# A change to a kernel

A Trainium2 kernel in raw Bass. Each change is traced through the code before it is run; then its result is given, and at the end why.

## The inputs

From the reference program:

~~~python
D_MODEL = 1024
BATCH = 1
SEQ = 256
DEPTH = 2
N_A = DEPTH // 2
N_B = DEPTH - N_A
N_DENSE = (DEPTH + 1) // 2
N_MOE = DEPTH // 2
GLA_HEADS = 4
GLA_DK = D_MODEL // 2 // GLA_HEADS
GLA_DV = D_MODEL // GLA_HEADS
GLA_QK = GLA_HEADS * GLA_DK
GLA_V = GLA_HEADS * GLA_DV
GLA_GATE_RANK = 16
GLA_GATE_NORM = 16.0
GLA_CHUNK = 64
GLA_IN = 2 * GLA_QK + GLA_V + GLA_GATE_RANK + GLA_V
SB_HEADS = 8
SB_HEAD_DIM = D_MODEL // SB_HEADS
SB_BLOCK = 128
FFN_DIM = 2816
N_EXPERTS = 8
TOP_K = 2
EXPERT_DIM = 3584
RMS_EPS = 1e-6
HEAD_DIM = 64
A_HEADS = 16
A_WIDTH = A_HEADS * HEAD_DIM
DILATED_PAIRS = ((128, 1), (512, 4), (2048, 16))
B_HEADS = D_MODEL // (2 * HEAD_DIM)
B_QK_WIDTH = 2 * B_HEADS * HEAD_DIM
B_V_DIM = 2 * HEAD_DIM
B_WIDTH = B_HEADS * B_V_DIM
IN_WIDTHS = (A_WIDTH, A_WIDTH, A_WIDTH, A_WIDTH,
             B_QK_WIDTH, B_QK_WIDTH, B_WIDTH, B_WIDTH,
             D_MODEL, D_MODEL)
IN_TOTAL = sum(IN_WIDTHS)
ROPE_THETA = 500000.0
ROPE_DIM = HEAD_DIM // 4
def setup_inputs(seed=0):
    out = dict(first_inputs(seed))
    for name, value in second_inputs(seed + 1).items():
        if name != "x":
            out[name + "_2"] = value
    return out
def setup_inputs(seed=0):
    import zlib
    import numpy as np
    out = dict(_drawn_inputs(seed))
    spreads = {}
    factors = {'norm_w_2': 3.996, 'lambda_k1_2': 3.127, 'subln_w_2': 8.0}
    for name, (base, spread) in spreads.items():
        noise = np.random.default_rng([zlib.crc32(name.encode()), seed]).standard_normal(out[name].shape)
        drawn = base * np.exp(spread * noise) if base else spread * noise
        out[name] = jnp.asarray(drawn.astype(out[name].dtype))
    for name, factor in factors.items():
        out[name] = (out[name] * factor).astype(out[name].dtype)
    return out
~~~

## The kernel

This version passes the check below. Parts that the changes do not touch are left out, as marked.

~~~python
import math
from contextlib import ExitStack, nullcontext
import concourse.bass as bass
from concourse import mybir
F32 = mybir.dt.float32
F32R = mybir.dt.float32r
I32 = mybir.dt.int32
ALU = mybir.AluOpType
ACT = mybir.ActivationFunctionType
AX = mybir.AxisListType.X
P = 128
D = 1024
S = 256
TT = S // P
# ... lines 15 to 23 left out
N_EXPERTS, EXPERT_DIM = 8, 3584
N_PAIRS = N_EXPERTS // 2
FC = 256
FFN_STEPS = FFN_DIM // FC
MOE_STEPS = EXPERT_DIM // FC
CAP = P
# ... lines 30 to 36 stand in the diff
NEG = -1e30
SLOT = 4 * 512
SPLIT = 3
LINE = 512
FIRST, SECOND = slice(0, SLOT // 2), slice(SLOT // 2, SLOT)
RING, RING_WIDE = 2, 4
MOE_RING = 9
# ... lines 44 to 49 left out
_CONST = [("ident", P), ("gains", N_GAINS), ("glamask", P), ("later", P), ("ones", P), ("sbmask", 384), ("upto", P), ("slots", 2 * P),
          ("causal", 384), ("dilneg", 384), ("cos", 16), ("sin", 16), ("before", 64), ("count_on", 16), ("row_at", 5), ("rank_at", 8), ("rank_key", 8), ("expert", 8), ("limit", 8)]
# ... lines 52 to 56 left out
def room(ctx, nc, name, shape, dt=F32):
    tensor = ctx.enter_context(nc.sbuf_tensor(name, shape, dt))
    rest = -(-(-math.prod(shape[1:]) // 8) * 32) % LINE
    if rest:
        ctx.enter_context(nc.sbuf_tensor(name + "_rest", [P, rest // 4], F32))
    return tensor
class Sem:
    def __init__(self, nc, ctx, name):
        self.sem = ctx.enter_context(nc.semaphore(name))
        self.base = 0
    def at(self, n):
        return self.base + n
    def close(self, n):
        self.base += n
class Sems:
    def __init__(self, K, names):
        self.of = {}
        for n in names:
            shared = names[n] if isinstance(names, dict) else n
            if shared not in K.sems:
                K.sems[shared] = Sem(K.nc, K.ctx, shared)
            self.of[n] = K.sems[shared]
    def __getitem__(self, name):
        return self.of[name].sem
    def at(self, name, n):
        return self.of[name].at(n)
    def close(self, **counts):
        for name, n in counts.items():
            self.of[name].close(n)
class Stream:
    def __init__(self, nc, ctx, prefix, high, low):
        self.nc, self.ctx, self.prefix, self.high, self.low = nc, ctx, prefix, high, low
        self.rounded = ctx.enter_context(nc.semaphore(prefix + "rounded"))
        self.split = ctx.enter_context(nc.semaphore(prefix + "split"))
# ... lines 91 to 94 left out
        self.landed = {}
# ... lines 96 to 132 left out
    def issue(self, sync, splits=None, upto=None):
        splits = self.ahead() if splits is None else splits
        while self.issued < (upto or len(self.tiles)) and self.parts[self.issued][1] <= splits:
            parts, need = self.parts.pop(self.issued)
            if need:
                sync.wait_ge(self.split, self.splits(need))
# ... lines 139 to 141 left out
    def round_tile(self, act, place, memory, landed, value, before, first_half=None):
        if first_half is not None:
            act.wait_ge(first_half, 16)
        else:
            act.wait_ge(landed, value)
        if before is not None:
            act.wait_ge(self.used, before)
        self.nc.scalar.activation(self.high[:, place, FIRST], memory[:, FIRST], ACT.Copy).then_inc(self.rounded_first, 1)
        if first_half is not None:
            act.wait_ge(landed, value)
        self.nc.scalar.activation(self.high[:, place, SECOND], memory[:, SECOND], ACT.Copy).then_inc(self.rounded, 1)
    def rest_of_tile(self, dve, place, memory, rounded):
# ... lines 154 to 157 left out
        self.nc.vector.tensor_tensor(self.low[:, place, SECOND], memory[:, SECOND], self.high[:, place, SECOND].bitcast(F32),
                                     ALU.subtract).then_inc(self.split, 1)
# ... lines 160 to 177 left out
def build(nc, I, out, stop=None, cap=CAP):
    with ExitStack() as ctx:
        K = Core()
        K.nc, K.I, K.ctx, K.cap = nc, I, ctx, cap
        K.block = ctx.enter_context(nc.Block())
        def sb(name, shape, dt=F32):
            return room(ctx, nc, name, shape, dt)
        K.h = sb("h", [P, TT, D])
        K.xT = (sb("xT_high", [P, KC, S], F32R), sb("xT_low", [P, KC, S], F32R))
        K.xn = sb("xn", [P, TT, D])
        K.ring = sb("ring", [P, RING, SLOT])
        high, low = sb("w_high", [P, SPLIT, SLOT], F32R), sb("w_low", [P, SPLIT, SLOT], F32R)
        K.consts = sb("consts_sb", [P, N_CONST])
        K.stat, K.sums, K.sums2 = sb("stat", [P, 4, TT]), sb("sums", [P, 2, TT]), sb("sums_again", [P, 2, TT])
        K.rstd, K.rstd1 = sb("rstd", [P, TT]), sb("rstd_first", [P, TT])
        K.bank = [ctx.enter_context(nc.psum_tensor(f"bank{i}", [P, 512], F32)) for i in range(8)]
        K.W = Stream(nc, ctx, "w_", high, low)
        K.s_x00, K.s_x01, K.s_half, K.s_x1, K.s_ident, K.s_consts, K.s_out = (ctx.enter_context(nc.semaphore(n)) for n in ("x_loaded_00", "x_loaded_01", "first_half_landed", "x_loaded_1", "ident_loaded", "consts_loaded", "out_stored"))
        K.mm, K.evac_act, K.evac_dve = (Sem(nc, ctx, n) for n in ("matmul", "evac_act", "evac_dve"))
        K.norm = {n: Sem(nc, ctx, n) for n in ("sumsq", "var", "std", "rstd", "xT_psum", "xT_high", "xT_low", "rowed", "sumsq2", "chain_norm", "std2",
                                               "h_scaled", "scaled_first", "scaled")}
        K.norm["chain"] = K.norm["chain_norm"]
        K.wr = tuple(sb("route_w_" + n, [P, KC, N_EXPERTS], F32R) for n in ("high", "low"))
        K.s_wr_high, K.s_wr_low = (ctx.enter_context(nc.semaphore("route_w_" + n)) for n in ("rounded", "rest"))
        K.gains_twice = sb("gains_twice", [P, KC])
        K.s_twice = ctx.enter_context(nc.semaphore("gains_twice"))
        K.w_router = sb("w_router", [P, KC, N_EXPERTS])
        K.s_router = ctx.enter_context(nc.semaphore("moe_router_loaded"))
        K.s_rows = ctx.enter_context(nc.semaphore("rows_loaded"))
        K.s_rowed = ctx.enter_context(nc.semaphore("rows_times_norm"))
        K.row_of_norm, K.row_last = sb("row_of_norm", [P, D]), sb("row_last", [P, D])
        K.lam_in = sb("lam_in", [P, 2, 4, B_HD])
        K.sems = {}
        for n in (
# ... lines 212 to 214 left out
            K.sems[n] = Sem(nc, ctx, n)
        K.hy = K.sems
        K.const = lambda name: K.consts[:, C_AT[name][0]:C_AT[name][0] + C_AT[name][1]]
        K.ident = K.const("ident")
        K.gains = K.const("gains")
        K.slots = [(i, K.ring[:, i, :]) for i in range(RING)]
        before_hybrid = ctx.enter_context(ExitStack())
        wide = room(before_hybrid, nc, "ring_wide", [P, RING_WIDE - RING, SLOT], F32)
        K.slots_wide = K.slots + [(RING + i, wide[:, i, :]) for i in range(RING_WIDE - RING)]
        K.put = nc.dram_tensor("expert_rows", (TT * S, D), F32).ap()
        K.s_put = ctx.enter_context(nc.semaphore("rows_put"))
# ... lines 226 to 254 left out
def load_rows(K, sync):
# ... lines 256 to 259 left out
    sync.dma_start(K.w_router[:], K.I["moe_w_router"][0].rearrange("(k p) n -> p k n", p=P)).then_inc(K.s_router, 16)
# ... lines 261 to 307 left out
def plan_proj(K, name, n, slots, head=False, given=0):
    at = list(range(K.W.taken, K.W.taken + given))
# ... lines 310 to 318 left out
    I, wide = K.I, K.slots_wide
    K.t_gla = plan_proj(K, "gla_in_tiles", 6, wide, True)
    K.t_gla_out = plan_proj(K, "gla_out_tiles", 2, wide, True)
    K.t_ffn = {u: K.W.plan(wide, tile_parts(I["ffn_tiles"][i])) for i, u in enumerate(step_order(FFN_STEPS))}
    K.t_sb = [K.W.plan(wide, tile_parts(I["sb_in_tiles"][2 * SB_BLOCKS[j][0] + half])) for j, half in tile_order(6, True)]
    K.t_sb_out = plan_proj(K, "sb_out_tiles", 2, wide, True)
    K.W.slot, K.t_moe = 0, len(K.W.tiles)
# ... lines 326 to 328 left out
    for sem, n in waits:
# ... lines 330 to 333 left out
class Turn:
    def __init__(self, K, targets, banks, ready, second=None):
        self.K, self.targets, self.banks, self.ready, self.nt = K, targets, banks, ready, len(targets)
        self.second = second
        self.base = {}
        for name, n in (("sumsq", 4), ("var", 1), ("std", 1), ("rstd", 1), ("xT_psum", 4), ("xT_high", 8 * self.nt), ("xT_low", 8 * self.nt)):
            sem = K.norm[name]
            self.base[name] = sem.base
            sem.close(n)
    def wait(self, eng, name, n):
        eng.wait_ge(self.K.norm[name].sem, self.base[name] + n)
    def part(self, n, j, t, pair=1):
# ... lines 346 to 355 left out
        K = self.K
# ... lines 357 to 366 left out
        K = self.K
        for j, (_, dst) in enumerate(self.targets):
# ... lines 369 to 379 left out
        K = self.K
# ... lines 381 to 391 left out
    def squares(self, act, n, scratch=None):
        K = self.K
        for t in range(TT):
            act.wait_ge(*self.ready(n, t))
            cols = slice(512 * n, 512 * (n + 1))
            K.nc.scalar.activation(K.xn[:, t, cols] if scratch is None else scratch[t][:], K.h[:, t, cols], ACT.Square, accum_out=K.sums[:, n, t:t + 1]).then_inc(K.norm["sumsq"].sem, 1)
# ... lines 398 to 405 left out
        self.K.nc.vector.scalar_tensor_tensor(out=self.K.stat[:, 0, :], in0=self.K.sums[:, 0, :], scalar=EPS * D, in1=self.K.sums[:, 1, :],
                                              op0=ALU.add, op1=ALU.add).then_inc(self.K.norm["var"].sem, 1)
# ... lines 408 to 413 left out
class LastNorm(Turn):
    def __init__(self, K, ready, row):
        self.row = row
        Turn.__init__(self, K, [], (), ready)
        for name, n in (("rowed", 3), ("scaled_first", 2), ("scaled", 2)):
            sem = K.norm[name]
            self.base[name] = sem.base
    def times_row(self, dve, n, ts=range(TT)):
        K = self.K
# ... lines 423 to 430 left out
        K = self.K
# ... lines 432 to 436 left out
        K = self.K
        self.wait(dve, "rowed", 2)
        K.nc.vector.tensor_scalar(K.h[:, 1, 0:512], K.h[:, 1, 0:512], K.rstd[:, 1:2], None, ALU.mult).then_inc(K.norm["scaled"].sem, 1)
        K.nc.vector.scalar_tensor_tensor(out=K.h[:, 1, 512:D], in0=K.h[:, 1, 512:D], scalar=K.rstd[:, 1:2], in1=self.row[:, 512:D],
                                         op0=ALU.mult, op1=ALU.mult).then_inc(K.norm["scaled"].sem, 1)
class TurnTwice(Turn):
    def __init__(self, K, targets, banks, ready, row, second):
        Turn.__init__(self, K, targets, banks, ready, second)
        self.row, self.two = row, {}
        for name, n in (("rowed", 4), ("sumsq2", 4), ("chain", 6), ("std2", 1), ("h_scaled", 4)):
            sem = K.norm[name]
            self.base[name] = sem.base
            sem.close(n)
    def times_row(self, dve, n):
        K = self.K
# ... lines 452 to 456 left out
    def squares_again(self, act, n):
        K = self.K
        for t in range(TT):
            self.wait(act, "rowed", 2 * n + t + 1)
            cols = slice(512 * n, 512 * (n + 1))
            K.nc.scalar.activation(K.xn[:, t, cols], K.h[:, t, cols], ACT.Square, accum_out=K.sums2[:, n, t:t + 1]).then_inc(K.norm["sumsq2"].sem, 1)
    def inverse(self, dve):
        K, n = self.K, 0
# ... lines 465 to 480 left out
        K = self.K
# ... lines 482 to 498 left out
        K = self.K
# ... lines 500 to 506 left out
def project(K, blocks, lhs, dst=None, head=None, tail=None, lhs_ready=(), target=lambda j: 0, between=None, begun=0):
    nc, W = K.nc, K.W
# ... lines 509 to 512 left out
    add = dst is None
# ... lines 514 to 595 left out
def added(K):
    base = (K.evac_act.base, K.evac_dve.base)
    return lambda n, t: ((K.evac_dve if t else K.evac_act).sem, base[t] + n + 1)
def block_half(nc, bank, lhs, W, place, t, half, pe, number, turned=None, closed=False):
# ... lines 600 to 608 left out
def transposes(nc, K, bank, srcs, width=P):
# ... lines 610 to 612 left out
def gla(K, head):
    nc, W, B = K.nc, K.W, K.bank
    first, first_out = K.t_gla[0], K.t_gla_out[0]
# ... lines 616 to 618 left out
    with ExitStack() as ctx:
        def sb(name, shape):
            return room(ctx, nc, name, shape, F32)
        def sem(name):
            return K.ctx.enter_context(nc.semaphore(name))
# ... lines 624 to 649 left out
        pair = lambda b: b[:].rearrange("p (h s) -> p h s", h=2)
# ... lines 651 to 668 left out
        with nullcontext(K.block) as block:
# ... lines 670 to 677 left out
            def _(pe):
                def tile_in(tile, t):
                    j, half = order[tile]
                    if j >= 2 and half == 0:
                        evac, base = ((K.evac_act, in_act), (K.evac_dve, in_dve))[t]
# ... lines 683 to 716 left out
                def score(g):
# ... lines 718 to 1037 left out
        ev.close(exp=2, z=1, ln=1, silu=2, values=4, oT_high=4, head_var=2, head_std=2, squared=8, score=2, qk_turned=4, yb=8, out=3,
                 chain=4, chain_b=2, turned=2, pT=2, masked=2, values_out=6, sigmoid=1, merged=4)
    return tail
def ffn(K, head):
    nc, W, B = K.nc, K.W, K.bank
    N, first = FFN_STEPS, W.taken
    W.taken += 3 * N
    number = K.t_ffn
    with ExitStack() as ctx:
# ... lines 1047 to 1055 left out
        with nullcontext(K.block) as block:
# ... lines 1057 to 1149 left out
            def _(dve):
# ... lines 1151 to 1154 left out
                def add(n, t):
# ... lines 1156 to 1159 left out
                    hv = K.h[:, t, n * 512:(n + 1) * 512]
                    nc.vector.tensor_tensor(hv, B[2 * t + n][:], hv, ALU.add).then_inc(f["added"], 1)
# ... lines 1162 to 1190 left out
    f.close(gu=N, silu=2 * N, hid=2 * N, tp=N, high=N, hT=N, down=3, added=4)
    return tail
def stick_breaking(K, head):
    nc, B, W = K.nc, K.bank, K.W
    W3 = 3 * P
    first, first_out = K.t_sb[0], K.t_sb_out[0]
# ... lines 1197 to 1199 left out
    with ExitStack() as ctx:
# ... lines 1201 to 1224 left out
        with nullcontext(K.block) as block:
# ... lines 1226 to 1229 left out
            def _(pe):
                def tile_in(v, t):
                    j, half = order[v]
                    if j >= 2 and half == 0:
                        evac, base = ((K.evac_act, in_act), (K.evac_dve, in_dve))[t]
                        pe.wait_ge(evac.sem, base + j - 1)
# ... lines 1236 to 1255 left out
                def score(i):
# ... lines 1257 to 1262 left out
                    for g in range(2):
                        z, h = B[6 + g], 2 * i + g
                        nc.tensor.matmul(z[:, 0:S], kT[:, h, 0:P], qT[:, h, :], start=True, stop=True)
                        nc.tensor.matmul(z[:, S:W3], kT[:, h, P:S], qT[:, h, P:S], start=True, stop=True).then_inc(e["score"], 1)
# ... lines 1267 to 1345 left out
            def _(act):
# ... lines 1347 to 1420 left out
                act.wait_ge(K.s_router, 16)
# ... lines 1422 to 1426 left out
            def _(dve):
                def tiles(upto):
                    W.prepare(dve, "dve", first + upto)
                def block_out(j):
                    dve.wait_ge(W.used, first + order.index((j, 1)) + 1)
# ... lines 1432 to 1435 left out
                def scaled(i):
                    if i >= 2:
                        dve.wait_ge(e["weights"], e.at("weights", i - 1))
                    for g in range(2):
                        dve.wait_ge(e["score"], e.at("score", 2 * i + g + 1))
# ... lines 1441 to 1462 left out
                def times_row(n, t):
# ... lines 1464 to 1466 left out
                    nc.vector.tensor_tensor(K.xn[:, t, cols], K.h[:, t, cols], K.row_of_norm[:, cols], ALU.mult).then_inc(K.s_rowed, 1)
                def add(j, t):
                    if j and t:
                        dve.wait_ge(W.used, first_out + 4)
# ... lines 1471 to 1536 left out
        e.close(turned=8, q_out=4, k_out=4, score=8, ln=4, exp=4, values=4, weights=4, oT_high=4, out=3)
    return tail
def next_tile(K, u):
    j, half = tile_order(20, True)[u]
    return K.I["hy0_tiles"][2 * j + half]
# ... lines 1542 to 1544 left out
class ExpertSems:
    def __init__(self, nc, ctx, prefix, stream, first, value, scattered_before, put=0, splits=None, free=None, hh_at=None, unsplit=None, memory=None):
        (self.sel, self.gath, self.xh, self.xg, self.silu, self.hid, self.tp, self.hh, self.hT, self.ya, self.yv, self.gps,
         self.gst, self.sc, self.add, self.half) = (
            ctx.enter_context(nc.semaphore(prefix + n)) for n in
# ... lines 1550 to 1554 left out
        self.put = put
# ... lines 1556 to 1558 left out
class Round:
    def __init__(self, few_by=None, lead=0):
        N = MOE_STEPS
# ... lines 1562 to 1569 left out
        self.at = {step: i for i, step in enumerate(self.seq)}
# ... lines 1571 to 1580 left out
def moe(K, head):
    nc, W, B = K.nc, K.W, K.bank
    E, N, PAIRS = N_EXPERTS, MOE_STEPS, N_PAIRS
    STEPS = 2 * N
    order = step_order(STEPS)
    PER = len(order)
    number = {u: i for i, u in enumerate(order)}
# ... lines 1588 to 1594 left out
    with ExitStack() as ctx:
# ... lines 1596 to 1598 left out
        slots = K.slots_wide + [(RING_WIDE + i, extra[:, i, :]) for i in range(MOE_RING - RING_WIDE)]
        first = K.t_moe
        W.slot = RING_WIDE
        rounds = [Round(FEW_BY.get(2 * n), 0 if n else LEAD) for n in range(PAIRS)]
        STATIC = number["guA", LEAD]
        for u in order[RING_WIDE:STATIC]:
            W.plan(slots, tile_parts(expert_tile(K, 0, *u)))
        runs, last_in, previous = list(W.tiles[first:]), {}, []
        for v in range(STATIC, PAIRS * PER + SPLIT):
            name, memory = slots[slot_at(v)]
            W.landed[name] += 16
            runs.append((memory, name, W.landed[name]))
        for v in range(PAIRS * PER + SPLIT):
            previous.append(last_in.get(slot_at(v)))
            last_in[slot_at(v)] = v
        run0 = runs[:PER]
# ... lines 1615 to 1626 left out
        placed = {n: by_place[:, i * TT * E:(i + 1) * TT * E].rearrange("p (t e) -> p t e", t=TT) for i, n in enumerate(("slot_of", "gate", "slot_over"))}
        placed_rows = by_place[:, 3 * TT * E:].rearrange("p (t e c) -> p t e c", t=TT, e=E)
        place_of = ahead[:, 0]
        sel = sb("sel", [P, TT, 2 * P], F32R)
        selT = sb("selT", [P, S], F32R)
        slot_gates = sb("slot_gates", [P, 2])
        chosen = sb("chosen", [P, TT, E])
        count = sb("count", [P, 2, TT, E])
# ... lines 1635 to 1641 stand in the diff
        rows = (sb("rows_high", [P, TT, D], F32R), sb("rows_low", [P, TT, D], F32R))
        xg = K.xT
        sg = sb("silu", [P, 2, FC])
        hid = sb("hidden", [P, 2, FC])
        hT = (sb("hiddenT_high", [P, 2, 2 * P], F32R), sb("hiddenT_low", [P, 2, 2 * P], F32R))
# ... lines 1647 to 1650 left out
        over_tile = lambda n, u: (n + u // PER, u % PER)
        def narrow_tile(n, u):
            n, u = over_tile(n, u)
            return n < PAIRS and rounds[n].narrow(order[u][1])
        split_tiles, last_at, made_splits, made_free = 0, {}, {}, {}
        for n in range(PAIRS + 1):
            for u in range(PER if n < PAIRS else SPLIT):
                at = n * PER + u
                made_splits[n, u] = first + split_tiles + (0 if narrow_tile(n, u) else 1)
# ... lines 1660 to 1663 left out
        wide_steps = [sum(not rounds[i // STEPS].narrow(i % STEPS) for i in range(n)) for n in range(PAIRS * STEPS + 1)]
        G = ExpertSems(nc, K.ctx, "moe_", W, first, lambda u, n: (W.landing[runs[n * PER + u][1]], runs[n * PER + u][2]), lambda m: m > PUT, PUT,
                       splits=lambda n, u: made_splits[over_tile(n, u)], free=lambda n, u: made_free[over_tile(n, u)], hh_at=lambda n, s: wide_steps[n * STEPS + s + 1], unsplit=narrow_tile, memory=lambda n, u: runs[n * PER + u][0])
        is_put = lambda pair: tuple(rounds[pair].place(pair, q) < PUT for q in range(2))
        slot_numbers = K.const("slots")
        first_sel = K.sems["roped"]
        few_gathered, few_ready = K.sems["q_out"], K.sems["k_out"]
        def make_few_sel(dve):
            dve.wait_ge(experts_placed.sem, experts_placed.at(1))
            for t in range(TT):
                ins = nc.vector.tensor_scalar(sel[:, t, P:].rearrange("p (h n) -> p h n", h=2), slot_numbers[:, 0:FEW].unsqueeze(1).broadcast_to([P, 2, FEW]),
                                              placed["slot_of"][:, t, 0:1], None, ALU.is_equal)
            ins.then_inc(first_sel.sem, 1)
# ... lines 1677 to 1687 left out
        def make_sel(dve, G, pair, slot_numbers, slot_of, first=False, r=plain):
            for t in range(TT):
                for q in range(2):
                    to, numbers = sel[:, t, q * P:(q + 1) * P], slot_numbers
                    if q and r.few:
                        to = to.rearrange("p (h n) -> p h n", h=2)
# ... lines 1694 to 1699 left out
        def gather(pe, G, n, turned, by_rows=False, before=plain):
# ... lines 1701 to 1718 left out
            for g, b in enumerate(GATHERED):
                if g == 1 and before.few:
                    pe.wait_ge(G.ya, 2 * before.place(n - 1, 1) + 2)
# ... lines 1722 to 1755 left out
        def scattered(dve, G, m):
            for i, (b, t, half) in enumerate(SCATTERED):
                dve.wait_ge(G.sc, 4 * G.multiplied(m) + i + 1)
                hv = K.h[:, t, half * 512:(half + 1) * 512]
                nc.vector.tensor_tensor(hv, B[b][:], hv, ALU.add).then_inc(G.add, 1)
# ... lines 1761 to 1769 left out
        def pe_run(pe, G, n, pair, first_step, late, put=(False, False), beside={}, r=plain):
# ... lines 1771 to 1798 left out
            def gate_up(s, half):
# ... lines 1800 to 1807 left out
                for k in range(4):
                    kk = 4 * half + k
                    if k % 2 == 0:
                        pe.wait_ge(F.split if k else F.split_first, G.splits(n, at - G.first))
# ... lines 1812 to 1817 left out
            def down(s, halves=(0, 1)):
# ... lines 1819 to 1822 left out
                for half in halves:
                    for f in range(2):
                        if half == 0:
                            pe.wait_ge(F.split if f else F.split_first, G.splits(n, at - G.first))
# ... lines 1827 to 1875 left out
        def act_run(act, G, n, last_tile, late, put=(False, False), beside={}, r=plain):
            def used(kind, s):
                return n * PER + (G.first + number[kind, s] + 1)
            def split(u):
# ... lines 1880 to 1889 left out
            def finished(q):
                m = r.place(n, q)
                act.wait_ge(G.half, m + 1)
                if put[q]:
                    if m >= 2:
                        act.wait_ge(K.s_put, 16 * (m - 1))
                    to, gate_of = K.xn[:, m % 2, :], slot_gates[:, q:q + 1]
                    if r.few and q:
                        act.wait_ge(G.stream.used, used("dn", r.last[q]))
                        nc.scalar.activation(to[:, 0:512], B[3][:], ACT.Copy, scale=gate_of).then_inc(G.ya, 2)
                        return
                    nc.scalar.activation(to[:, 0:512], B[0][:], ACT.Copy, scale=gate_of).then_inc(G.ya, 1)
                    act.wait_ge(G.stream.used, used("dn", r.last[q]))
                    nc.scalar.activation(to[:, 512:], B[1][:], ACT.Copy, scale=gate_of).then_inc(G.ya, 1)
# ... lines 1904 to 1941 left out
        def dve_run(dve, G, n, pair, last_tile, first_step, third_step, late, put=(False, False), rows_in={}, r=plain):
            def split(u):
# ... lines 1944 to 2004 left out
            split(number["dn", STEPS - 1])
        def rows_and_gates(dve):
            def then(ins):
                ins.then_inc(K.sems["chain"].sem, 1)
                K.sems["chain"].close(1)
                dve.wait_ge(K.sems["chain"].sem, K.sems["chain"].base)
            flat = lambda x: x.rearrange("p t e -> p (t e)")
            nc.vector.tensor_copy(row_gate[:, :, :, 1], gate[:, :, 0:E])
            then(nc.vector.tensor_tensor_scan(flat(count[:, 0]), K.const("count_on"), flat(chosen[:]), 0.0, ALU.mult, ALU.add))
            then(nc.vector.tensor_tensor(count[:, 1], count[:, 0], chosen[:], ALU.subtract))
            then(nc.vector.scalar_tensor_tensor(out=count[:, 0], in0=count[:, 1], scalar=float(S), in1=posm[:, :, 0:E], op0=ALU.mult, op1=ALU.subtract))
            for t in range(TT):
                ins = nc.vector.tensor_scalar(row_gate[:, t, :, 0], count[:, 0, t, :], K.const("row_at")[:, t:t + 1], None, ALU.add)
            ins.then_inc(rows_numbered.sem, 1)
        rows_numbered, experts_placed = K.sems["lam_dot"], K.sems["lam_exp"]
        def place_experts(pool):
            def then(ins):
                ins.then_inc(K.sems["chain_b"].sem, 1)
                K.sems["chain_b"].close(1)
                pool.wait_ge(K.sems["chain_b"].sem, K.sems["chain_b"].base)
# ... lines 2025 to 2032 left out
            pool.wait_ge(rows_numbered.sem, rows_numbered.at(1))
            by_places(placed["gate"], gate[:, :, 0:E])
            for c in range(2):
                by_places(placed_rows[:, :, :, c], row_gate[:, :, :, c])
            then(nc.gpsimd.tensor_copy(placed["slot_over"][:, :, 0:E], placed["slot_of"][:, :, 0:E]))
# ... lines 2038 to 2052 stand in the diff
                dve.wait_ge(experts_placed.sem, experts_placed.at(2))
            make_sel(dve, G, pair, slot_numbers[:, 0:P], placed["slot_of"], r=rounds[pair])
        overflows = {}
        W.taken += PER
        with nullcontext(K.block) as block:
            @block.gpsimd
            def _(pool):
                pool.wait_ge(K.s_ident, 80)
                place_experts(pool)
                for m in range(PUT):
                    pool.wait_ge(G.gst, m + 1)
                    pool.wait_ge(G.ya, 2 * m + 2)
                    if m:
                        pool.wait_ge(K.s_put, 16 * m)
# ... lines 2067 to 2072 stand in the diff
                    n, v = divmod(previous[pair * PER + u], PER)
                    memory, name, _ = runs[pair * PER + u]
                    if narrow_tile(n, v):
                        sync.wait_ge(W.used, first + n * PER + v + 1)
                    else:
                        sync.wait_ge(W.split, made_splits[n, v])
                    sync.dma_start(memory, src).then_inc(W.landing[name], 16)
                W.issue(sync, first + STATIC)
                overflows["SP"] = overflowing(K, sync, table)
                placed_expert = [0 if m == 1 else sync.value_load(table[0:1, E + 1 + m:E + 2 + m], min_val=0, max_val=E - 1) for m in range(E)]
                sync.wait_ge(K.s_xn, TT)
                sync.dma_start(K.row_of_norm[:], K.I["final_norm"].partition_broadcast(P)).then_inc(K.s_rows, 16)
# ... lines 2085 to 2101 stand in the diff
                for pair in range(PAIRS):
                    pe_run(pe, G, pair, pair, lambda: None, (lambda: gather(pe, G, pair + 1, pair * STEPS + STEPS - 1, before=rounds[pair])) if pair < PAIRS - 1 else None,
                           put=is_put(pair), beside={} if pair else {LEAD - 1: few_gather}, r=rounds[pair])
                overflows["PE"] = overflowing(K, pe, table)
                scatter(pe, G, E - 1)
# ... lines 2107 to 2109 left out
                for t in range(TT):
                    last = block_half(nc, B[t], K.xT, W, (first + PAIRS * PER) % SPLIT, t, 0, pe, G.splits(PAIRS, 0),
# ... lines 2112 to 2114 left out
            def _(act):
# ... lines 2116 to 2118 left out
                for pair in range(PAIRS):
                    if pair == 1:
                        overflows["ACT"] = overflowing(K, act, table)
                    act_run(act, G, pair, *((PER + SPLIT, lambda: gathered_act(act, G, pair + 1, rounds[pair + 1].few)) if pair < PAIRS - 1 else (PER + 1, None)),
                            put=is_put(pair), beside={} if pair else {LEAD - 1: few_gathered_act}, r=rounds[pair])
                act.wait_ge(K.s_twice, 1)
                tail.act(act, 0)
                round_tile(act, G, PAIRS - 1, PER + 1)
            @block.vector
            def _(dve):
                W.prepare(dve, "dve", first + 1)
                gathered_dve(dve, G, 0)
                W.prepare(dve, "dve", first + SPLIT)
                for pair in range(PAIRS):
                    more = pair < PAIRS - 1
                    if pair == 1:
                        overflows["DVE"] = overflowing(K, dve, table)
# ... lines 2136 to 2142 stand in the diff
                tail.dve(dve, 0)
                rest_of_tile(dve, G, PAIRS - 1, PER + 1)
        first_sel.close(2)
        rows_numbered.close(1)
        experts_placed.close(2)
# ... lines 2148 to 2153 stand in the diff
        for u in range(1, SPLIT):
            W.tiles.append(runs[PAIRS * PER + u])
        W.issued = len(W.tiles)
        W.cursor["act"] = W.cursor["dve"] = W.taken + 2
        for u in range(SPLIT):
            W.last[run0[u][1]] = W.taken + u
        moe_overflow(K, tail, overflows, table, order, number, slots, run0, lambda dve, G, pair: make_sel(dve, G, pair, slot_numbers[:, P:2 * P], placed["slot_over"]),
                     gather, gathered_act, gathered_dve, scatter, scattered, round_tile, rest_of_tile, pe_run, act_run, dve_run)
    return tail
def total(nc, then, out, x):
    part = lambda i, n=1: x[tuple([slice(None)] * (len(x.shape) - 1) + [slice(i, i + n)])]
# ... lines 2165 to 2170 left out
def moe_overflow(K, tail, overflows, table, order, number, slots, run0, make_sel, gather, gathered_act, gathered_dve, scatter, scattered,
                 round_tile, rest_of_tile, pe_run, act_run, dve_run):
    nc, PAIRS, PER = K.nc, N_PAIRS, len(order)
    F = Stream(nc, K.ctx, "over_", K.W.high, K.W.low)
    landed, per_slot = [], {}
    for i, (kind, c) in enumerate(order):
# ... lines 2177 to 2179 left out
        else:
            F.landing[name], F.landed[name] = K.W.landing[name], K.W.landed[name]
        per_slot[name] = per_slot.get(name, 0) + 16
        landed.append(F.landed[name] + per_slot[name])
    finished = K.ctx.enter_context(nc.semaphore("over_finished"))
    left = K.ctx.enter_context(nc.semaphore("over_left"))
    again_landed, again_high, again_low = (K.ctx.enter_context(nc.semaphore("over_again_" + n)) for n in ("landed", "rounded", "split"))
    G = ExpertSems(nc, K.ctx, "over_", F, 0, lambda u, n: (F.landing[run0[u][1]], n * per_slot[run0[u][1]] + landed[u]), lambda m: m % 2,
                   splits=lambda n, u: n * PER + (u + 1), free=lambda n, u: n * PER + (u - SPLIT + 1), hh_at=lambda n, s: n * 2 * MOE_STEPS + s + 1, unsplit=lambda n, u: False, memory=lambda n, u: run0[u][0])
    def each(eng, some, body, after):
        with eng.If(some > 0):
            with eng.Fori(0, PAIRS) as pair:
                more = eng.value_load(table[0:1, bass.ds(pair, 1)], min_val=0, max_val=1)
# ... lines 2193 to 2196 left out
    with nullcontext(K.block) as block:
        @block.sync
        def _(sync):
            def body(pair, n):
                sync.wait_ge(K.W.split, K.W.splits(K.W.taken + 2))
# ... lines 2202 to 2204 left out
                for u, (kind, c) in enumerate(order):
                    if u >= MOE_RING:
                        sync.wait_ge(F.split, n * PER + (u - MOE_RING + 1))
# ... lines 2208 to 2210 left out
            def after():
                for u in range(SPLIT):
                    sync.dma_start(run0[u][0], next_tile(K, u)).then_inc(again_landed, 16)
# ... lines 2214 to 2278 left out
def route(K, posm, gate, ch, table, ahead, place_of, rows, head, choose):
    nc, B, E = K.nc, K.bank, N_EXPERTS
    with ExitStack() as ctx:
# ... lines 2282 to 2291 left out
        s_mm, s_ch, s_d, s_ex, s_high, s_xn, v, K.s_table = (K.ctx.enter_context(nc.semaphore("route_" + n)) for n in
                                         ("matmuls", "chosen", "shifted", "exp", "rows_high", "rows", "chain", "table"))
        K.s_xn = s_xn
        counted, tabled = K.sems["roped_b"], K.sems["chain_b"]
        with nullcontext(K.block) as block:
# ... lines 2297 to 2331 left out
            def _(act):
# ... lines 2333 to 2337 left out
                for t in range(TT):
                    nc.scalar.activation(rows[0][:, t, :], K.xn[:, t, :], ACT.Copy, scale=K.rstd[:, t:t + 1]).then_inc(s_high, 1)
# ... lines 2340 to 2344 left out
            def _(dve):
# ... lines 2346 to 2353 left out
                for t in range(TT):
                    cols = slice(512, D)
                    nc.vector.tensor_tensor(K.xn[:, t, cols], K.h[:, t, cols], K.row_of_norm[:, cols], ALU.mult).then_inc(K.s_rowed, 1)
# ... lines 2357 to 2367 left out
                before = K.const("before").rearrange("p (e f) -> p e f", e=E).unsqueeze(1).broadcast_to([P, TT, E, E])
# ... lines 2369 to 2392 left out
            def _(pool):
# ... lines 2394 to 2401 left out
                before, behind, square = tie[:, 0], tie[:, 1], [P, E, E]
# ... lines 2403 to 2435 left out
    K.t_before_a, K.t_beside_a, K.t_beside_b = blocks[:a], blocks[a:b], blocks[b:]
# ... lines 2437 to 2472 left out
    def close(self):
        for sem in (self.K.mm, self.K.evac_act, self.K.evac_dve):
            sem.close(self.n)
# ... lines 2476 to 2485 left out
def hybrid(K, layer, head):
# ... lines 2487 to 2508 left out
    with ExitStack() as ctx:
# ... lines 2510 to 2537 left out
        def close(**counts):
            for name, n in counts.items():
                E[name].close(n)
# ... lines 2541 to 2556 left out
        def rope_a(dve, v):
            def chain(ins):
                ins.then_inc(E["chain"].sem, 1)
                E["chain"].close(1)
                dve.wait_ge(E["chain"].sem, E["chain"].base)
            if v in ROPE_AT:
                i = ROPE_AT[v]
                dve.wait_ge(K.evac_act.sem, projected_before + 2 * (BEFORE_A.index(i) + 1))
# ... lines 2565 to 2578 left out
        with nullcontext(K.block) as block:
# ... lines 2580 to 2583 left out
            def _(pe):
                def two_scores(h):
# ... lines 2586 to 2591 left out
                    for t, cols in PARTS:
                        for m in range(2):
                            rows = slice(64 * m, 64 * m + 64)
                            last = nc.tensor.matmul(B[SCORE_BANK[m]][:, cols], q[rows, t * P:(t + 1) * P], k[rows, 0:(t + 1) * P], start=True, stop=True)
                            if t:
                                last.then_inc(E["score"].sem, 1)
# ... lines 2598 to 2602 left out
                def values(h):
# ... lines 2604 to 2606 left out
                    if h in (8, 12):
                        wait(pe, "first_out", h // 4 - 1)
# ... lines 2609 to 2763 left out
        with nullcontext(K.block) as block:
# ... lines 2765 to 2768 left out
            def _(pe):
                def score(h):
# ... lines 2771 to 2912 left out
        number = {u: v for v, u in enumerate(tiles)}
# ... lines 2914 to 2917 left out
        with nullcontext(K.block) as block:
# ... lines 2919 to 2999 left out
            def _(dve):
# ... lines 3001 to 3020 left out
                for v, (name, n, half) in enumerate(tiles):
# ... lines 3022 to 3051 left out
                    if half and name == "out":
                        if layer == 0:
                            head.rows_scaled(dve)
                        for t in range(TT):
                            hv = K.h[:, t, 512 * n:512 * (n + 1)]
# ... lines 3057 to 3163 left out
~~~

## The check

Each version is built for the chip and then run in the instruction-level simulator with its race detector on. The run must end, and the outputs must be finite and agree with the reference within bounds. A version can fail by a data race, a semaphore race, a deadlock, NaN or inf, wrong values, a read of memory that it has not written, or a refusal by the build. The simulator fills memory that was never written with NaN and refuses most reads of bytes that still belong to an earlier tile.

## Change 1, to the kernel above

~~~diff
--- before.py
+++ after.py
@@ -30,7 +30,7 @@
 FEW = P // 2
 RANK_AT = (4, 0, 2, 5, 1, 6, 3, 7)
 NARROW = (0, 2, 4, 6)
-FEW_BY = {0: 24, 2: 24, 4: 24, 6: 18}
+FEW_BY = {0: 24, 2: 24, 4: 24, 6: 22}
 LEAD = 5
 A_H, A_HD = 16, 64
 B_H, B_HD = 8, 64
@@ -1635,7 +1635,7 @@
         row_gate = sb("row_and_gate", [P, TT, E, 2])
         row_of = sb("row_of_slot", [P, E], I32)
         PUT = E - 1
-        summed_rows = K.sems["score"]
+        summed_rows, second_rows = K.sems["score"], K.sems["first_out"]
         weighted = sb("sel_weighted", [P, TT, P])
         picked = weighted[:, :, 0:E * E].rearrange("p t (n e) -> p t n e", n=E)
         summed = sb("gate_summed", [P, S])
@@ -2038,15 +2038,7 @@
             for m in NARROW:
                 ins = nc.gpsimd.tensor_scalar(placed["slot_over"][:, :, m:m + 1], placed["slot_of"][:, :, m:m + 1], float(CAP - FEW), None, ALU.add)
             ins.then_inc(experts_placed.sem, 1)
-        ROWS_AT = {0: 22, 1: 26}
-        def add_rows(dve, k, t, half):
-            dve.wait_ge(K.s_router, 16 + 32 * (k + 1))
-            hv = K.h[:, t, half * 512:(half + 1) * 512]
-            nc.vector.tensor_tensor(hv, K.xn[:, t, half * 512:(half + 1) * 512], hv, ALU.add).then_inc(summed_rows.sem, 1)
-        def add_block(dve, k, t):
-            for half in range(2):
-                add_rows(dve, k, t, half)
-        add_at = lambda dve: {ROWS_AT[k] + t: (lambda k=k, t=t: add_block(dve, k, t)) for k in range(2) for t in range(TT)}
+        rows_back = ((K.xn, K.s_router, 16), (slots[SPLIT - 1][1].rearrange("p (t d) -> p t d", t=TT), second_rows.sem, second_rows.base))
         tail = TurnTwice(K, [(K.gains_twice, K.xT)], ((4, 5), (6, 7)), lambda n, t: (G.add, 4 * G.multiplied(E - 1) + 2 * n + t + 1), K.row_of_norm, (6, 7))
         def next_sel(dve, pair):
             if pair == 1:
@@ -2067,6 +2059,14 @@
                     to, rows_from, rows_to = (K.put.rearrange("r (h c) -> (r h) c", h=2), K.xn[:, m % 2, 0:512], 2 * TT * S) if m in NARROW else (K.put, K.xn[:, m % 2, :], TT * S)
                     nc.gpsimd.indirect_dma_start(out=to, out_offset=bass.IndirectOffsetOnAxis(ap=row_of[:, m:m + 1], axis=0), in_=rows_from,
                                                  in_offset=None, bounds_check=rows_to - 1, oob_is_err=False).then_inc(K.s_put, 16)
+                for k, (from_put, landed, before) in enumerate(rows_back):
+                    pool.wait_ge(landed, before + 16 * TT)
+                    if k:
+                        pool.wait_ge(summed_rows.sem, summed_rows.at(2 * TT))
+                    for t in range(TT):
+                        for half in range(2):
+                            cols = slice(half * 512, (half + 1) * 512)
+                            nc.gpsimd.tensor_tensor(K.h[:, t, cols], from_put[:, t, cols], K.h[:, t, cols], ALU.add).then_inc(summed_rows.sem, 1)
             @block.sync
             def _(sync):
                 def load(pair, u, src):
@@ -2085,17 +2085,19 @@
                 for pair in range(PAIRS):
                     for u in range(0 if pair else STATIC, PER):
                         load(pair, u, expert_tile(K, placed_expert[rounds[pair].place(pair, rounds[pair].seq[order[u][1]][0])], order[u][0], rounds[pair].seq[order[u][1]][1]))
-                        if pair == PAIRS - 1 and u in [number["guA", ROWS_AT[k]] for k in range(2)]:
-                            k = [number["guA", ROWS_AT[k]] for k in range(2)].index(u)
-                            if k:
-                                sync.wait_ge(summed_rows.sem, summed_rows.at(2 * TT))
-                            else:
-                                sync.wait_ge(K.s_put, 16 * PUT)
-                            for t in range(TT):
-                                rows_at = (k * TT + t) * P
-                                sync.dma_start(K.xn[:, t, :], K.put[rows_at:rows_at + P, :]).then_inc(K.s_router, 16)
-                for u in range(SPLIT):
-                    load(PAIRS, u, next_tile(K, u))
+                def read_rows(k):
+                    to, landed, _ = rows_back[k]
+                    for t in range(TT):
+                        rows_at = (k * TT + t) * P
+                        sync.dma_start(to[:, t, :], K.put[rows_at:rows_at + P, :]).then_inc(landed, 16)
+                load(PAIRS, 0, next_tile(K, 0))
+                sync.wait_ge(K.s_put, 16 * PUT)
+                read_rows(0)
+                sync.wait_ge(W.split, made_splits[divmod(previous[PAIRS * PER + SPLIT - 1], PER)])
+                read_rows(1)
+                load(PAIRS, 1, next_tile(K, 1))
+                sync.wait_ge(summed_rows.sem, summed_rows.at(4 * TT))
+                load(PAIRS, 2, next_tile(K, 2))
             @block.tensor
             def _(pe):
                 gather(pe, G, 0, None, True)
@@ -2136,7 +2138,8 @@
                     dve_run(dve, G, pair, pair, PER + (SPLIT if more else 1), lambda: None,
                             (lambda: next_sel(dve, pair + 1)) if more else lambda: None,
                             (lambda: gathered_dve(dve, G, pair + 1, rounds[pair + 1].few)) if more else None, put=is_put(pair), r=rounds[pair],
-                            rows_in={LEAD - 3: lambda: make_few_sel(dve), LEAD - 2: lambda: rows_and_gates(dve)} if pair == 0 else {} if more else add_at(dve))
+                            rows_in={LEAD - 3: lambda: make_few_sel(dve), LEAD - 2: lambda: rows_and_gates(dve)} if pair == 0 else {})
+                dve.wait_ge(summed_rows.sem, summed_rows.at(4 * TT))
                 scattered(dve, G, E - 1)
                 dve.wait_ge(K.s_rows, 160)
                 dve.wait_ge(K.s_twice, 1)
@@ -2148,6 +2151,7 @@
         few_gathered.close(1)
         few_ready.close(1)
         summed_rows.close(4 * TT)
+        second_rows.close(16 * TT)
         W.unsplit = len(NARROW) * 3 * N
         W.taken = first + PAIRS * PER
         W.tiles += [None] * (W.taken + 1 - len(W.tiles))
~~~

### Trace

1. The diff, in its own order:
 - `FEW_BY[6]` goes from 18 to 22. This affects the step order of pair 3 and which tiles are narrow.
 - `second_rows` names `K.sems["first_out"]`.
 - `ROWS_AT`, `add_rows`, `add_block` and `add_at` go. `rows_back` gives two landing places: `K.xn` with `K.s_router` above 16, and `slots[2]` with `second_rows` above its base.
 - Pool gains eight `tensor_tensor` adds into `K.h`.
 - SP reads `K.put` after all of pair 3's loads, between the loads of the three tiles that follow.
 - DVE loses its adds and gains a wait on `summed_rows` before `scattered`.
 - `second_rows.close(16 * TT)` is added.

2. Shapes. `slots[SPLIT - 1]` is entry 2, since `K.slots` has 2 entries and `wide` follows; its memory is `wide[:, 0, :]`, 2048 floats. The view "p (t d) -> p t d" with t=2 gives d=1024. Each read moves `K.put[rows_at:rows_at + 128, :]` into `[128, 1024]`. For k=0 rows_at is 0 and 128; for k=1 it is 256 and 384. The tensor has TT*S = 512 rows, so the last row read is 511. No new buffer is allocated.

3. Operands of the Pool add: `from_put[:, t, cols]` and `K.h[:, t, cols]`, both fp32, both SBUF, 128 partitions by 512. No PSUM is touched, which the Trainium skill's GPSIMD page requires. The output is exactly in1, so each element is overwritten in place after being read. Legal.

4. Semaphore counts. `K.s_router` holds 16 from `w_router`; two reads bring 48, and Pool waits 16 + 16*2 = 48. `second_rows` gets 32 and Pool waits base + 32. Both are full totals, so no partial DMA count can satisfy them; the DMA page warns of intermediate values and of a shared semaphore between DMAs, and here only the sum of both DMAs is awaited. `summed_rows` gets 4 from k=0 and 4 from k=1: the wait at 2*TT=4 is met after the first four, and `at(4 * TT)` = 8 after all. The close of 8 was there already.

5. Is `first_out` free here? The hybrid waits `wait(pe, "first_out", h // 4 - 1)` and `K.hy = K.sems`, so the name belongs to the shared set; its creation list is in lines 212 to 214, left out. The base moves by 32, matching the 32 increments, so hybrid waits start above them. Nothing printed in gla, ffn or stick_breaking closes that name, which agrees with a zero start for its DMA use.

6. Pool against Pool. The GPSIMD page says successive Pool instructions are no barrier between Q7 cores. For one k the four adds touch disjoint (t, half) blocks. For k=1 the same `K.h` blocks are read again, and `pool.wait_ge(summed_rows.sem, summed_rows.at(2 * TT))` stands before them. Moreover each core serves its own partitions. Ordered.

7. Is `K.put` complete when SP reads it? `sync.wait_ge(K.s_put, 16 * PUT)` is 112, all seven scatters, which Pool issues for m=0..6. The same wait shows that their source reads of `K.xn` are over, and those followed ACT's writes through `G.ya`. So `read_rows(0)` may overwrite `K.xn`. Does place 7 also write `K.xn` at its finish? The non-put branch of `finished` falls in lines 1904 to 1941, left out; the printed put branch is the one that names `K.xn`, and place 7 has `put` False.

8. Is slot 2 free at `read_rows(1)`? SP waits `W.split` for `made_splits[divmod(previous[338], PER)]`, with PER = 3*28 = 84 and PAIRS*PER = 336. The helper `load` chooses between `W.used` and `W.split` by `narrow_tile`, and here only split is used. Could the previous tile be narrow? Then `made_splits` lacks its +1, and the DMA could overtake a PE read. The previous user of slot 2 is tile 317, u = 65, which is `guA` of step 22. With few_by 22, taken as the step by which the narrow expert is finished, steps 22 to 27 belong to the wide expert. The tile is then split, DVE's split follows ACT's rounding, and both reads of the memory are done. `Round` itself is left out, but values up to 24 serve other pairs.

9. Is tile 338 really in slot 2? `slot_at` is not printed. The line `W.last[run0[u][1]] = W.taken + u` and the overflow's reload into `run0[u][0]` both need the next tiles in slots 0, 1, 2. After `read_rows(1)`, `load(PAIRS, 1, ...)` goes to slot 1, not to the row buffer. `load(PAIRS, 2, ...)` waits `summed_rows` at 8, when Pool has finished with slot 2. Closed.

10. Deadlock. DVE runs `dve_run(... PER + 1 ...)` for pair 3, splitting tile 336 among the rest, then waits 8. SP loads 336 before its `s_put` wait; that load waits an old `W.used` only. `s_put` 112 needs `G.ya` 14, from ACT's finish of places 0 to 6, which does not depend on the row reads or on tiles 337 and 338. SP's split wait concerns a pair 3 tile, split by DVE before its new wait. Pool then adds, giving 8. DVE needs tile 337 only at `rest_of_tile(..., PER + 1)`, at the end; SP issues it before waiting 8. Tile 338 is not needed by the moe block, `cursor` being taken + 2. No cycle.

11. `K.h` against others. The put experts do not touch `K.h`; `scattered(dve, G, E - 1)` adds place 7 after the wait at 8. ACT's squares wait `G.add`, which follows, so they neither read `K.h` early nor write `K.xn` while Pool reads it. Route's DVE reads of `K.h` precede the gathers, and Pool comes through `G.ya` and `s_put`. Overflow adds come later on DVE. DVE's removed adds were the only old users of the k=0 and k=1 reads, and SP's old wait at 4 was replaced by separate buffers.

12. The sum is unchanged: two rows per token plus the place 7 scatter. Moving few_by delays place 6 at most to step 22, and the reads now come after all loads, so the old need for 18 is gone.

13. Weighing: the riskiest new access is the DMA of put rows into slot 2, closed by the `W.split` wait before it and the `summed_rows` wait of 8 before tile 338. What remains open lies in unprinted lines (`Round`, `slot_at`, the non-put finish), none of which shows a fault. The forecast is a pass.

Verdict before the run: it passes the check (chance of passing: 77 in 100).

### Result

The version passed the check. It also gave the right result on a Trainium2 chip.

## Why change 1 passed

A near version failed with a data race:

~~~text
RaceCondition: Single-core race (core 0)
READ(h) without proper synchronization with prior op WRITE(h) which is Pool instruction #65, but this READ is only synchronized with Pool instructions through #57.
Prior Instruction I-4102 :  PL TensorTensor wait:S[moe_router_loaded]>=48 out=[dt.float32@h_set:[[2048, 128], [1, 512]]] in=[dt.float32@xn_set:[[2048, 128], [1, 512]], dt.float32@h_set:[[2048, 128], [1, 512]]] op=AluOpType.add  update:S[score]++1
Current Instruction I-4107 :  PL TensorTensor wait:S[first_out]>=32 out=[dt.float32@h_set:[[2048, 128], [1, 512]]] in=[dt.float32@ring_wide_set:[[4096, 128], [1, 512]], dt.float32@h_set:[[2048, 128], [1, 512]]] op=AluOpType.add  update:S[score]++1
~~~

From that version to this one:

~~~diff
--- before.py
+++ after.py
@@ -2060,6 +2060,8 @@
                     nc.gpsimd.indirect_dma_start(out=to, out_offset=bass.IndirectOffsetOnAxis(ap=row_of[:, m:m + 1], axis=0), in_=rows_from,
                                                  in_offset=None, bounds_check=rows_to - 1, oob_is_err=False).then_inc(K.s_put, 16)
-                for from_put, landed, before in rows_back:
+                for k, (from_put, landed, before) in enumerate(rows_back):
                     pool.wait_ge(landed, before + 16 * TT)
+                    if k:
+                        pool.wait_ge(summed_rows.sem, summed_rows.at(2 * TT))
                     for t in range(TT):
                         for half in range(2):
~~~

The place most easily broken is Pool adding twice to the same `K.h` block. For each `k` Pool issues four `tensor_tensor` adds, one per `(t, half)`. Within one `k` the blocks are disjoint; the first add of `k=1` reads the block that the first add of `k=0` wrote.

The near version had only `pool.wait_ge(landed, before + 16 * TT)` between the two groups. That orders Pool behind the DMAs, not behind its own adds. The message names the pair: I-4102, waiting `moe_router_loaded` at 48 and writing `h`, and I-4107, waiting `first_out` at 32 and reading `h`.

This version adds `if k: pool.wait_ge(summed_rows.sem, summed_rows.at(2 * TT))`. Each add raises `score` by 1, so its base plus 4 is reached only when all four adds of `k=0` are complete, and no `k=1` add can have counted before it. The run passed in the simulator and on a chip.

The rule comes from the message: a read of `h` needs a completion wait on the earlier Pool write. The Trainium skill's GPSIMD page states the hazard where a different core wrote the partitions. Both adds here start at partition 0 over 128 partitions. Whether the near version goes wrong on a chip: not run.

The trace in hindsight. Step 6 decided it: it found the repeated `K.h` blocks and the wait at `2 * TT`. Its extra reason, "each core serves its own partitions", did not satisfy the checker in the near version; the wait is what closes the case.

Step 11 holds where it says that SP's old wait at 4 was replaced by separate buffers: that wait kept the second read from overwriting `K.xn`, and the second read now goes to slot 2. Pool's new wait at 4 serves another purpose, the order of its own adds into `K.h`.

Steps 7, 8 and 9 rested on left-out lines: the non-put finish, `Round` and `slot_at`. Step 8 also guessed what 22 means, and step 12 leaned on that guess. The pass settles these doubts for the inputs run. Step 5's doubt about `first_out` is settled likewise.

To carry over. When accumulation moves to the Pool queue and one block of SBUF is added to twice, check for a wait on the first add's completion semaphore, or an explicit drain, before the second; a wait on the DMA that feeds the second add does not order the two adds when that DMA was issued without a wait for the first add.
